# A change to a kernel

A Trainium2 kernel in raw Bass for eight cores. Each change is traced through the code before it is run; then its result is given, and at the end why.

## The inputs

From the reference program:

~~~python
D_MODEL = 1024
BATCH = 8
SEQ = 4096
DEPTH = 1
CONV_CH = 1024
CONV_WIDTH = 31
ATTN_GROUPS = ((128, 1), (512, 4), (2048, 16))
HEADS_PER_GROUP = 8
HEAD_DIM = 64
N_ATTN_HEADS = HEADS_PER_GROUP * len(ATTN_GROUPS)
ATTN_WIDTH = N_ATTN_HEADS * HEAD_DIM
SLOT_WIDTH = HEADS_PER_GROUP * HEAD_DIM
N_BRANCH = 2
D_FF = 2816
FFN_CONV_WIDTH = 3
RMS_EPS = 1e-6
LN_EPS = 1e-5
MASK_VALUE = -1e30
SPLIT_SIZES = (CONV_CH, CONV_CH, ATTN_WIDTH, ATTN_WIDTH, ATTN_WIDTH)
IN_WIDTH = sum(SPLIT_SIZES) + N_BRANCH * D_MODEL
def setup_inputs(seed: int = 0) -> dict:
    key = jax.random.key(seed)
    ks = jax.random.split(key, 17)
    f32 = jnp.float32
    def nrm(k, shape, scale):
        return jax.random.normal(k, shape, f32) * scale
    return {
        "x": jax.random.normal(ks[0], (BATCH, SEQ, D_MODEL), f32),
        "norm_mix_g": 1.0 + nrm(ks[1], (DEPTH, D_MODEL), 0.05),
        "w_in": nrm(ks[2], (DEPTH, D_MODEL, IN_WIDTH), D_MODEL ** -0.5),
        "b_gate": nrm(ks[3], (DEPTH, N_BRANCH * D_MODEL), 0.01),
        "conv_dw_w": nrm(ks[4], (DEPTH, CONV_WIDTH, CONV_CH), CONV_WIDTH ** -0.5),
        "conv_dw_b": nrm(ks[5], (DEPTH, CONV_CH), 0.01),
        "conv_ln_g": 1.0 + nrm(ks[6], (DEPTH, CONV_CH), 0.05),
        "conv_ln_b": nrm(ks[7], (DEPTH, CONV_CH), 0.01),
        "w_conv_out": nrm(ks[8], (DEPTH, CONV_CH, D_MODEL), CONV_CH ** -0.5),
        "w_attn_out": nrm(ks[9], (DEPTH, SLOT_WIDTH, D_MODEL), SLOT_WIDTH ** -0.5),
        "w_out": nrm(ks[10], (DEPTH, D_MODEL, D_MODEL), D_MODEL ** -0.5),
        "norm_ffn_g": 1.0 + nrm(ks[11], (DEPTH, D_MODEL), 0.05),
        "w_up": nrm(ks[12], (DEPTH, D_MODEL, 2 * D_FF), D_MODEL ** -0.5),
        "ffn_dw_w": nrm(ks[13], (DEPTH, FFN_CONV_WIDTH, 2 * D_FF), FFN_CONV_WIDTH ** -0.5),
        "ffn_dw_b": nrm(ks[14], (DEPTH, 2 * D_FF), 0.01),
        "w_down": nrm(ks[15], (DEPTH, D_FF, D_MODEL), D_FF ** -0.5),
        "norm_final_g": 1.0 + nrm(ks[16], (D_MODEL,), 0.05),
    }
~~~

## The kernel

This version passes the check below. Parts that the changes do not touch are left out, as marked.

~~~python
from contextlib import ExitStack
import numpy as np
import concourse.bass as bass
import concourse.mybir as mybir
from concourse.bass_utils import run_bass_kernel_spmd
F32 = mybir.dt.float32
BF16 = mybir.dt.bfloat16
I32 = mybir.dt.int32
AF = mybir.ActivationFunctionType
ALU = mybir.AluOpType
S_LEN = 4096
D = 1024
# ... lines 13 to 15 left out
V_G1, V_BGA, V_BGB, V_CB, V_LNG, V_LNB, V_G2, V_FB, V_CW, V_FW, V_N = 0, 8, 16, 24, 32, 40, 48, 56, 100, 348, 480
def cap(base, dims):
    return bass.AP(tensor=base.tensor, offset=base.offset, ap=[list(base.ap[0])] + [list(d) for d in dims])
def dap(t, offset, dims):
    return bass.AP(tensor=t, offset=offset, ap=[list(d) for d in dims])
def mm_group(e, out, pairs):
    n = len(pairs)
    ins = None
    for i, (lhsT, rhs) in enumerate(pairs):
        ins = e.matmul(out, lhsT=lhsT, rhs=rhs, start=(i == 0), stop=(i == n - 1))
    return ins
def build():
    nc = bass.Bass("TRN2", target_bir_lowering=False)
    def din(name, shape):
        return nc.dram_tensor(name, list(shape), F32, kind="ExternalInput")
# ... lines 31 to 52 left out
    act_scr = nc.dram_tensor("act_scr", [2816, S_LEN], BF16, kind="Internal")
    top = ExitStack()
    with top:
        cnt = [0]
        def sb(st, name, shape, dt):
            cnt[0] += 1
            return st.enter_context(nc.sbuf_tensor("t%d_%s" % (cnt[0], name), list(shape), dt))
        def sem(name):
            return top.enter_context(nc.semaphore(name))
        def sem_list(name, n):
            return [sem("%s%d" % (name, i)) for i in range(n)]
        ps = top.enter_context(nc.psum_tensor("ps", [128, 4096], F32))
        psb = ps.bitcast(BF16)
        def bank(k):
            return ps[:, k * 512:(k + 1) * 512]
        uT = sb(top, "uT", [128, 8, S_LEN], BF16)
        vecs = sb(top, "vecs", [128, V_N], F32)
        ident = sb(top, "ident", [128, 128], BF16)
# ... lines 71 to 76 left out
        def vcol(c, n=1):
            return vecs[:, c:c + n]
        def tr8(e, src, tb):
            ins = None
            for kc in range(8):
                ins = e.transpose(psb[:, tb * 1024 + kc * 128: tb * 1024 + (kc + 1) * 128],
# ... lines 83 to 88 left out
        with ExitStack() as st:
# ... lines 90 to 99 left out
            with nc.Block() as blk:
                @blk.sync
                def _(e):
                    e.dma_start(out=vecs[:], in_=vecs_d).then_inc(vecs_in, 16)
                    for i in range(32):
                        if i >= 4:
                            e.wait_ge(xs_p, i - 3)
                        e.dma_start(out=xt[i % 4][:], in_=x_d[i * 128:(i + 1) * 128, :]).then_inc(x_in[i % 4], 16)
                @blk.scalar
                def _(e):
                    e.wait_ge(consts, 3)
                    for i in range(32):
                        j = i % 2
                        e.wait_ge(x_in[i % 4], 16 * (i // 4 + 1))
                        if i >= 1:
                            e.wait_ge(std_a, i)
                        e.activation(out=junk[:], in_=xt[i % 4][:], func=AF.Square,
                                     accum_out=ssq[j][:]).then_inc(sq_a, 1)
                        e.wait_ge(sq_a, i + 1)
                        if i >= 2:
                            e.wait_ge(rstd_v, i - 1)
                        e.activation(out=std[j][:], in_=ssq[j][:], func=AF.Sqrt, bias=eps6[:],
                                     scale=1.0 / D).then_inc(std_a, 1)
                @blk.gpsimd
                def _(e):
                    e.iota(iot[:, 0:128], [[-1, 128]], base=0, channel_multiplier=1).then_inc(iota_p, 1)
                    e.wait_ge(ident_v, 2)
                    e.iota(iot[:], [[-1, 448]], base=192, channel_multiplier=1).then_inc(iota_p, 1)
                    for i in range(32):
                        j = i % 2
                        e.wait_ge(rstd_v, i + 1)
                        if i >= 2:
                            e.wait_ge(tr_t, i - 1)
                        e.tensor_scalar(out=xs[j][:], in0=xt[i % 4][:], scalar1=rstd[j][:], scalar2=1.0,
                                        op0=ALU.mult, op1=ALU.mult).then_inc(xs_p, 1)
                @blk.vector
                def _(e):
# ... lines 137 to 164 left out
                def _(e):
                    e.wait_ge(ident_v, 2)
                    for i in range(32):
                        e.wait_ge(xs_p, i + 1)
                        if i >= 2:
                            e.wait_ge(uT_v, i - 1)
                        tr8(e, xs[i % 2], i % 2).then_inc(tr_t, 1)
# ... lines 172 to 177 left out
        with ExitStack() as st:
# ... lines 179 to 184 left out
            A_, G_, Y_ = (0, 1), (2, 3), (4, 5, 6)
# ... lines 186 to 188 left out
            zero_v, dg_v, z_v, tap_v = sem("zero_v"), sem("dg_v"), sem("z_v"), sem("tap_v")
            a_t, g_t, y_t = sem("a_t"), sem("g_t"), sem("y_t")
# ... lines 191 to 195 left out
            with nc.Block() as blk:
                @blk.gpsimd
                def _(e):
                    for c in range(8):
                        b = c % 2
                        if c >= 2:
                            e.wait_ge(a_t, (c - 1) * 8)
                        e.dma_start(out=wa[b][:], in_=w_a_d[c]).then_inc(wa_in[b], 16)
                        if c >= 2:
                            e.wait_ge(g_t, (c - 1) * 8)
                        e.dma_start(out=wg[b][:], in_=w_g_d[c]).then_inc(wg_in[b], 16)
                        if c == 2:
                            for q in range(2):
                                e.dma_start(out=wco[:, 4 * q:4 * q + 4], in_=w_co_d[:, 4 * q:4 * q + 4]).then_inc(wco_in, 16)
                            for q in range(2):
                                e.dma_start(out=wgA[:, 4 * q:4 * q + 4], in_=w_gA_d[:, 4 * q:4 * q + 4]).then_inc(wgA_in, 16)
                        if c == 4:
                            for q in range(4):
                                e.dma_start(out=wv[:, 2 * q:2 * q + 2], in_=w_v_d[:, 2 * q:2 * q + 2]).then_inc(wv_in, 16)
                @blk.tensor
                def _(e):
                    for c in range(8):
                        b = c % 2
                        for step in range(10):
                            if step < 8:
# ... lines 221 to 223 left out
                                tsl = slice(tt * 512, (tt + 1) * 512)
# ... lines 225 to 246 left out
                def _(e):
                    for c in range(8):
                        b = c % 2
                        for step in range(10):
                            if step < 8:
                                n = c * 8 + step
                                k = step % 2
                                e.wait_ge(g_t, n + 1)
                                if n >= 2:
                                    e.wait_ge(z_v, n - 1)
                                e.activation(out=sg[k][:], in_=bank(G_[k]), func=AF.Sigmoid).then_inc(sg_a, 1)
                            ct = step - 2
                            if ct >= 0:
                                m = c * 8 + ct
                                e.wait_ge(tap_v, NV * (m + 1))
                                if c >= 2 and ct == 0:
                                    e.wait_ge(y_out[b], 16 * (c // 2))
                                e.activation(out=yb[b][:, ct * 512:(ct + 1) * 512], in_=bank(Y_[ct % 3]),
                                             func=AF.Identity, bias=vcol(V_CB + c)).then_inc(yb_a, 1)
                @blk.vector
                def _(e):
# ... lines 268 to 300 left out
                def _(e):
                    for c in range(8):
                        b = c % 2
                        e.wait_ge(yb_a, 8 * (c + 1))
                        e.dma_start(out=y_scr.ap()[c * 128:(c + 1) * 128, :], in_=yb[b][:]).then_inc(y_out[b], 16)
                    for b in range(2):
                        e.wait_ge(y_out[b], 64)
                    e.wait_ge(wco_in, 32)
                    e.wait_ge(wgA_in, 32)
                    e.wait_ge(wv_in, 64)
        mA_out = sem("mA_out")
        v_out = sem_list("v_out", 2)
        with ExitStack() as st:
# ... lines 314 to 329 left out
            m_t, q_t, v_t, c_t, ga_t = sem("m_t"), sem("q_t"), sem("v_t"), sem("c_t"), sem("ga_t")
# ... lines 331 to 339 left out
            with nc.Block() as blk:
                @blk.sync
                def _(e):
# ... lines 343 to 367 left out
                def _(e):
                    for tt in range(8):
                        b = tt % 2
                        e.wait_ge(y_in[b], 16 * (tt // 2 + 1))
                        if tt >= 1:
                            e.wait_ge(q_t, tt)
                        e.tensor_tensor(out=ysq[:], in0=yt[b][:], in1=yt[b][:], op=ALU.mult).then_inc(ysq_p, 1)
                        e.wait_ge(mean_v, tt + 1)
                        if tt >= 1:
                            e.wait_ge(silu_a, 8 * tt)
                        e.tensor_tensor(out=tnF[:], in0=yt[b][:], in1=cap(mean[:, 0:1], [[0, 8], [1, 512]]),
                                        op=ALU.subtract).then_inc(sub_p, 1)
                        e.wait_ge(rstd_a, tt + 1)
                        e.wait_ge(sub_p, tt + 1)
                        e.tensor_tensor(out=tnF[:], in0=tnF[:], in1=cap(rstd[:, 0:1], [[0, 8], [1, 512]]),
                                        op=ALU.mult).then_inc(mul_p, 1)
                @blk.tensor
                def _(e):
                    e.wait_ge(set_v, 3)
                    for tt in range(9):
# ... lines 388 to 405 left out
                        if tt >= 1:
                            sb_ = sT[(tt - 1) % 2]
                            tsl = slice((tt - 1) * 512, tt * 512)
                            e.wait_ge(silu_a, 8 * tt)
                            for dc in range(8):
# ... lines 411 to 415 left out
                                mm_group(e, bank(C_[k]), [(wco[:, kc, dsl], sb_[:, kc, :])
                                                          for kc in range(8)]).then_inc(c_t, 1)
                                if u >= 2:
                                    e.wait_ge(ga_a, u - 1)
                                mm_group(e, bank(GA_[k]), [(wgA[:, kc, dsl], uT[:, kc, tsl])
                                                           for kc in range(8)]).then_inc(ga_t, 1)
                @blk.scalar
                def _(e):
                    for tt in range(9):
                        b = tt % 2
                        if tt < 8:
                            e.wait_ge(var_v, tt + 1)
                            e.activation(out=var[:], in_=var[:], func=AF.Ln, bias=eps5[:], scale=1.0).then_inc(ln_a, 1)
# ... lines 429 to 431 left out
                            e.activation(out=rstd[:], in_=var[:], func=AF.Exp, scale=-0.5).then_inc(rstd_a, 1)
                            for i in range(4 * tt, 4 * tt + 4):
                                u = 3 * i + 1
                                e.wait_ge(v_t, u + 1)
# ... lines 436 to 439 left out
                                e.activation(out=vt[i % 2][:, 8:16, 0:64], in_=v_psum(u),
                                             func=AF.Identity).then_inc(vt_a, 1)
                        if tt >= 1:
                            for dc in range(8):
# ... lines 444 to 448 left out
                                e.activation(out=ga[k][:], in_=bank(GA_[k]), func=AF.Sigmoid,
                                             bias=vcol(V_BGA + dc)).then_inc(ga_a, 1)
                        if tt < 8:
# ... lines 452 to 454 left out
                            for c in range(8):
                                e.activation(out=sT[b][:, c, :], in_=tnF[:, c, :], func=AF.Silu, bias=vcol(V_LNB + c),
                                             scale=vcol(V_LNG + c)).then_inc(silu_a, 1)
                @blk.vector
                def _(e):
# ... lines 460 to 463 left out
                    for tt in range(9):
                        if tt < 8:
# ... lines 466 to 472 left out
                            e.tensor_tensor(out=var[:], in0=mean[:], in1=mean[:], op=ALU.mult).then_inc(msq_v, 1)
# ... lines 474 to 476 left out
                            for i in range(4 * tt, 4 * tt + 4):
                                for n in (0, 2):
                                    u = 3 * i + n
                                    e.wait_ge(v_t, u + 1)
# ... lines 481 to 483 left out
                        if tt >= 1:
                            for dc in range(8):
# ... lines 486 to 491 left out
                                e.tensor_tensor(out=mA[:, dc, :], in0=bank(C_[k]), in1=ga[k][:],
                                                op=ALU.mult).then_inc(mA_v, 1)
        stW1.close()
        at_out = sem("at_out")
        with ExitStack() as st:
            qT = [sb(st, "qT%d" % i, [128, S_LEN], BF16) for i in range(2)]
            kT = [sb(st, "kT%d" % i, [128, S_LEN], BF16) for i in range(2)]
# ... lines 499 to 506 left out
            osum = sb(st, "osum", [128, 2, S_LEN], F32)
            at = sb(st, "at", [128, S_LEN], BF16)
# ... lines 509 to 558 left out
            vone_p = sem("vone_p")
            q_t, k_t, s_t, o_t = sem("q_t2"), sem("k_t2"), sem("s_t2"), sem("o_t2")
            q_a, p_a, ef_a, ef0_a, rl_a, rq_a = sem("q_a2"), sem("p_a2"), sem("ef_a"), sem("ef0_a"), sem("rl_a"), sem("rq_a")
            k_v, p_v, o_v, e_v, e0_v, at_v = sem("k_v2"), sem("p_v2"), sem("o_v2"), sem("e_v"), sem("e0_v"), sem("at_v")
            def norm_due(n):
                return n >= 4 and n % 3 == 1
            with nc.Block() as blk:
                @blk.gpsimd
                def _(e):
                    for n, (p, g) in enumerate(seq):
                        b = n % 2
                        if n >= 2:
                            e.wait_ge(q_t, 8 * (n - 1))
                        e.dma_start(out=wq[b][:], in_=w_q_d[4 * g + p]).then_inc(wq_in[b], 16)
                        if n >= 2:
                            e.wait_ge(k_t, 8 * (n - 1))
                        e.dma_start(out=wk[b][:], in_=w_k_d[4 * g + p]).then_inc(wk_in[b], 16)
                        if n < 2:
                            e.memset(vb[b][:], 1.0).then_inc(vone_p, 1)
                @blk.sync
                def _(e):
# ... lines 580 to 616 left out
                def _(e):
                    def proj(n):
                        b = n % 2
                        for tt in range(8):
                            tsl = slice(tt * 512, (tt + 1) * 512)
# ... lines 622 to 628 left out
                            mm_group(e, bank(QK_[0]), [(wq[b][:, kc, :], uT[:, kc, tsl])
                                                       for kc in range(8)]).then_inc(q_t, 1)
                            if tt >= 1 or n >= 1:
                                e.wait_ge(k_v, 8 * n + tt)
                            mm_group(e, bank(QK_[1]), [(wk[b][:, kc, :], uT[:, kc, tsl])
                                                       for kc in range(8)]).then_inc(k_t, 1)
                    def front(n, g, c, kb, u):
# ... lines 636 to 640 left out
                        for h in range(2):
                            hp = slice(64 * h, 64 * h + 64)
                            ins = e.matmul(ps[0:KP, bks[h] * 512: bks[h] * 512 + N], lhsT=kT[b][hp, koff:koff + KP],
                                           rhs=qT[b][hp, qoff:qoff + N], start=True, stop=True)
                        ins.then_inc(s_t, 1)
                    def back(n, g, c, kb, u):
# ... lines 647 to 652 left out
                        if g == 2:
# ... lines 654 to 657 left out
                            for h in range(2):
                                ins = e.matmul(ps[0:128, bk * 512 + h * 256: bk * 512 + h * 256 + 256],
                                               lhsT=vb[b][:, 2 * c + kb, h, :], rhs=pt[:, h * 256:(h + 1) * 256],
                                               start=(kb == 0 and h == 0), stop=True, skip_group_check=True)
                            ins.then_inc(o_t, 1)
# ... lines 663 to 668 left out
                        for h in range(2):
                            vl = vb[b][0:KP, base + kb, h, :]
                            if kb >= 1:
                                nq = kb - 1
                                col = OB_[(nq // 2) % 2] * 512 + h * 256 + (nq % 2) * 128
                                ins = e.matmul(ps[0:128, col:col + 128], lhsT=vl, rhs=pt[0:KP, h * N: h * N + 128],
                                               start=False, stop=True, skip_group_check=True)
                            if kb <= nb - 1:
                                nq = kb
                                col = OB_[(nq // 2) % 2] * 512 + h * 256 + (nq % 2) * 128
                                ins = e.matmul(ps[0:128, col:col + 128], lhsT=vl, rhs=pt[0:KP, h * N + N - 128: h * N + N],
                                               start=(nq % 2 == 0 and h == 0), stop=True, skip_group_check=True)
                        ins.then_inc(o_t, 1)
# ... lines 682 to 699 left out
                def _(e):
                    def norm_tile(p, tt):
                        tsl = slice(tt * 512, (tt + 1) * 512)
                        for h in range(2):
# ... lines 704 to 706 left out
                            e.activation(out=rl[64:128, :], in_=osum[64:128, h, tsl], func=AF.Ln).then_inc(rl_a, 1)
# ... lines 708 to 710 left out
                            e.activation(out=rq[h][0:64, :], in_=rl[64:128, :], func=AF.Exp, scale=-1.0).then_inc(rq_a, 1)
                    def proj(n):
# ... lines 713 to 715 left out
                        for h in range(2):
                            head = 8 * g + 2 * p + h
                            slope = 2.0 ** (-(head + 1) / 3.0)
                            for j, (Et, c0) in enumerate(e_views(n)):
# ... lines 720 to 722 left out
                                e.activation(out=Ef[:], in_=DW[:, c0:c0 + 256], func=AF.Exp, scale=-slope * r).then_inc(ef_a, 1)
                            if g != 2:
# ... lines 725 to 727 left out
                                e.activation(out=Ef0[:], in_=DW[:, 192:320], func=AF.Exp, scale=-slope * r).then_inc(ef0_a, 1)
# ... lines 729 to 731 left out
                        for tt in range(8):
                            if r == 1:
                                qo, qi = qT[b][:, tt * 512:(tt + 1) * 512], bank(QK_[0])
                            else:
                                qo = cap(qT[b][:, tt * ni: tt * ni + 1], [[L, r], [1, ni]])
                                qi = cap(ps[:, QK_[0] * 512: QK_[0] * 512 + 1], [[1, r], [r, ni]])
                            e.wait_ge(q_t, 8 * n + tt + 1)
                            e.activation(out=qo, in_=qi, func=AF.Identity, scale=0.125).then_inc(q_a, 1)
# ... lines 740 to 744 left out
                    for n in range(NSEQ):
# ... lines 746 to 749 left out
                        for i in range(len(bl) + LAG):
                            if i < len(bl):
# ... lines 752 to 757 left out
                                e.activation(out=cap(pT[u % NSLOT][0:KP, 0:1], [[N, 2], [1, N]]),
                                             in_=cap(ps[0:KP, bks[0] * 512: bks[0] * 512 + 1], [[512, 2], [1, N]]),
# ... lines 760 to 766 left out
                def _(e):
                    def norm_tile(p, tt):
                        tsl = slice(tt * 512, (tt + 1) * 512)
                        for h in range(2):
# ... lines 771 to 774 left out
                            e.tensor_tensor(out=at[64 * h:64 * h + 64, tsl], in0=osum[0:64, h, tsl], in1=rq[h][0:64, :],
                                            op=ALU.mult).then_inc(at_v, 1)
                    def proj(n):
# ... lines 778 to 780 left out
                        for h in range(2):
                            for j, (Et, c0) in enumerate(e_views(n)):
                                e.wait_ge(ef_a, NEV[n] + h * len(e_views(n)) + j + 1)
                                e.tensor_tensor(out=Et[:, h, :], in0=Ef[:], in1=VW[:, c0:c0 + 256], op=ALU.mult).then_inc(e_v, 1)
                            if g != 2:
                                e.wait_ge(ef0_a, NE0[n] + h + 1)
                                e.tensor_tensor(out=E0[b][:, h, :], in0=Ef0[:], in1=VW[:, 192:320],
                                                op=ALU.mult).then_inc(e0_v, 1)
# ... lines 789 to 791 left out
                        for tt in range(8):
                            if r == 1:
                                ko, ki = kT[b][:, tt * 512:(tt + 1) * 512], bank(QK_[1])
                            else:
                                ko = cap(kT[b][:, tt * ni: tt * ni + 1], [[L, r], [1, ni]])
                                ki = cap(ps[:, QK_[1] * 512: QK_[1] * 512 + 1], [[1, r], [r, ni]])
# ... lines 798 to 802 left out
                    for n in range(NSEQ):
# ... lines 804 to 811 left out
                        for i in range(len(bl) + LAG):
                            if i < len(bl):
# ... lines 814 to 816 left out
                                ptv = cap(pT[u % NSLOT][0:KP, 0:1], [[N, 2], [1, N]])
# ... lines 818 to 824 left out
                                e.tensor_tensor(out=ptv, in0=ptv, in1=ee, op=ALU.mult).then_inc(p_v, 1)
                            if i >= LAG:
# ... lines 827 to 832 left out
                                if g == 2:
                                    dst = cap(osum[0:128, 0, c:c + 1], [[S_LEN, 2], [r, 256]])
                                    src = bank(bk)
                                else:
                                    G2 = kb // 2 - 1
                                    dst = cap(osum[0:128, 0, 256 * G2 * r + c: 256 * G2 * r + c + 1], [[S_LEN, 2], [r, 256]])
                                    src = cap(ps[0:128, bk * 512: bk * 512 + 1], [[256, 2], [1, 256]])
# ... lines 840 to 845 left out
                                else:
                                    e.wait_ge(o_v, 16 * n)
                                    e.tensor_tensor(out=dst, in0=dst, in1=src, op=ALU.add).then_inc(o_v, 1)
# ... lines 849 to 852 left out
        with ExitStack() as st:
# ... lines 854 to 868 left out
            AO_, GB_, H_, TB_ = (0, 1), (2, 3), 4, (6, 7)
            wgB_in, wao_in, wo_in = sem("wgB_in"), sem("wao_in"), sem("wo_in")
            mA_in, at_in, x3_in = sem_list("mA_in", 2), sem_list("at_in", 2), sem_list("x3_in", 2)
            gb_t, ao_t, h_t, tr_t = sem("gb_t"), sem("ao_t"), sem("h_t"), sem("tr3_t")
            gb_a, sq_a = sem("gb_a"), sem("sq3_a")
            tm_v, h_v, xs_v, uT_v = sem("tm_v"), sem("h_v"), sem("xs3_v"), sem("uT3_v")
            mg_p, std_p, rstd_p = sem("mg_p"), sem("std_p"), sem("rstd_p")
            with nc.Block() as blk:
                @blk.sync
                def _(e):
                    def load_a(tt):
# ... lines 880 to 882 left out
                        e.dma_start(out=mAt[b][:], in_=dap(mA_scr, tt * 512, [[S_LEN, 128], [128 * S_LEN, 8], [1, 512]])
# ... lines 884 to 886 left out
                        e.dma_start(out=att[b][:], in_=dap(attn_scr, tt * 512, [[S_LEN, 128], [128 * S_LEN, 4], [1, 512]])
# ... lines 888 to 906 left out
                def _(e):
# ... lines 908 to 913 left out
                    def merge(tt, dc):
# ... lines 915 to 921 left out
                        e.tensor_tensor(out=mg[b][:, dc, :], in0=tm[u % 2][:], in1=mAt[b][:, dc, :],
                                        op=ALU.add).then_inc(mg_p, 1)
                    for dc in range(8):
                        merge(0, dc)
                    for i in range(32):
# ... lines 927 to 934 left out
                        e.tensor_scalar(out=std[k][:], in0=ssq[k][:], scalar1=1.0 / D, scalar2=1e-6, op0=ALU.mult,
                                        op1=ALU.add).then_inc(std_p, 1)
# ... lines 937 to 941 left out
                def _(e):
                    def gates(tt, dc):
                        u = tt * 8 + dc
                        b = tt % 2
                        tsl = slice(tt * 512, (tt + 1) * 512)
                        k = dc % 2
                        dsl = slice(dc * 128, (dc + 1) * 128)
# ... lines 949 to 952 left out
                        mm_group(e, bank(GB_[k]), [(wgBt[:, kc, dsl], uT[:, kc, tsl]) for kc in range(8)]).then_inc(gb_t, 1)
# ... lines 954 to 959 left out
                        mm_group(e, bank(AO_[k]), [(wao[:, kc, dsl], att[b][:, kc, :]) for kc in range(4)]).then_inc(ao_t, 1)
# ... lines 961 to 968 left out
                    for i in range(32):
# ... lines 970 to 977 left out
                        for half in range(2):
                            ins = mm_group(e, bank(H_ + half), [(mg[tt % 2][:, kc, j * 128:(j + 1) * 128],
                                                                 wo[:, kc, half * 512:(half + 1) * 512]) for kc in range(8)])
                        ins.then_inc(h_t, 1)
# ... lines 982 to 985 left out
                def _(e):
                    def gate(u):
# ... lines 988 to 990 left out
                        e.activation(out=gb[u % 2][:], in_=bank(GB_[u % 2]), func=AF.Sigmoid,
                                     bias=vcol(V_BGB + u % 8)).then_inc(gb_a, 1)
# ... lines 993 to 1007 left out
                def _(e):
                    def gated(u):
# ... lines 1010 to 1013 left out
                        e.tensor_tensor(out=tm[u % 2][:], in0=bank(AO_[u % 2]), in1=gb[u % 2][:], op=ALU.mult).then_inc(tm_v, 1)
# ... lines 1015 to 1017 left out
                            e.wait_ge(gb_t, 8 * (i // 4 + 1))
                        norm_to_uT(e, i, TB_[i % 2], V_G2).then_inc(uT_v, 1)
                    for u in range(8):
                        gated(u)
                    for i in range(32):
                        tt, j = i // 4, i % 4
                        k = i % 2
                        if tt + 1 < 8:
                            gated(8 * (tt + 1) + 2 * j)
                            gated(8 * (tt + 1) + 2 * j + 1)
                        e.wait_ge(h_t, i + 1)
                        e.wait_ge(x3_in[k], 16 * (i // 2 + 1))
                        if i >= 2:
                            e.wait_ge(h_out[k], 16 * (i // 2))
                            e.wait_ge(sq_a, i - 1)
                            e.wait_ge(xs_v, i - 1)
                        e.tensor_tensor(out=hT[k][:], in0=ps[:, H_ * 512:(H_ + 2) * 512], in1=xt[k][:],
                                        op=ALU.add).then_inc(h_v, 1)
                        e.wait_ge(rstd_p, i + 1)
                        if i >= 2:
                            e.wait_ge(tr_t, i - 1)
                        e.tensor_scalar(out=xs[k][:], in0=hT[k][:], scalar1=rstd[k][:], scalar2=None,
                                        op0=ALU.mult).then_inc(xs_v, 1)
                        if i >= 2:
                            back(i - 2)
                    back(30)
                    back(31)
        stW4 = ExitStack()
        wd = sb(stW4, "wd", [128, 22, 1024], BF16)
        actt0 = sb(stW4, "actt0", [128, 22, 512], BF16)
        NPRE = 20
        wd_in, act0_in = sem("wd_in"), sem("act0_in")
        ab_out = sem_list("ab_out", 2)
# ... lines 1051 to 1184 stand in the diff
                        b = i % 2
                        if i == 21:
                            e.wait_ge(ab_out[0], 160)
                            e.wait_ge(ab_out[1], 160)
                            for q in range(2):
# ... lines 1190 to 1196 stand in the diff
                    e.wait_ge(wd_in, 176)
                    e.wait_ge(act0_in, 32)
        with ExitStack() as st:
            gF = sb(st, "gFb", [128, D], F32)
            actt = [actt0, sb(st, "actt1", [128, 22, 512], BF16)]
            ht = [sb(st, "ht%d" % i, [128, D], F32) for i in range(2)]
            h2 = [sb(st, "h2%d" % i, [128, D], F32) for i in range(2)]
            ot = [sb(st, "ot%d" % i, [128, D], F32) for i in range(2)]
            junk = sb(st, "junk5", [128, D], BF16)
            ssq = [sb(st, "ssq5%d" % i, [128, 1], F32) for i in range(2)]
            std = [sb(st, "std5%d" % i, [128, 1], F32) for i in range(2)]
            rstd = [sb(st, "rstd5%d" % i, [128, 1], F32) for i in range(2)]
            gF_in = sem("gF_in")
            act_in, ht_in, ot_out = sem_list("act_in", 2), sem_list("ht_in", 2), sem_list("ot_out", 2)
            d_t, h2_v, rstd_v, ot_v, sq_a, std_a = (sem("d_t"), sem("h2_v"), sem("rstd5_v"), sem("ot_v"), sem("sq5_a"),
                                                    sem("std5_a"))
            with nc.Block() as blk:
                @blk.sync
                def _(e):
                    def load_act(tt):
                        b = tt % 2
                        if tt == 0:
                            e.dma_start(out=actt[0][:, NPRE:22],
                                        in_=dap(act_scr, NPRE * 128 * S_LEN, [[S_LEN, 128], [128 * S_LEN, 22 - NPRE], [1, 512]])
                                        ).then_inc(act_in[0], 16)
                            return
                        if tt >= 2:
                            e.wait_ge(d_t, 4 * (tt - 1))
                        for q in range(2):
                            e.dma_start(out=actt[b][:, 11 * q:11 * q + 11],
                                        in_=dap(act_scr, 11 * q * 128 * S_LEN + tt * 512,
                                                [[S_LEN, 128], [128 * S_LEN, 11], [1, 512]])).then_inc(act_in[b], 16)
                    def load_h(i):
                        if i < 32:
                            if i >= 2:
# ... lines 1232 to 1248 left out
                def _(e):
                    for i in range(32):
                        tt, j = i // 4, i % 4
                        b = tt % 2
                        hb = (i % 4) * 2
                        if j == 0:
                            e.wait_ge(act_in[b], 32 * (tt // 2 + 1) - (16 if b == 0 else 0))
                        if i >= 4:
                            e.wait_ge(h2_v, i - 3)
                        for half in range(2):
                            ins = mm_group(e, bank(hb + half), [(actt[b][:, kc, j * 128:(j + 1) * 128],
                                                                 wd[:, kc, half * 512:(half + 1) * 512]) for kc in range(22)])
                        ins.then_inc(d_t, 1)
                @blk.vector
                def _(e):
                    e.wait_ge(gF_in, 16)
                    for i in range(32):
                        k = i % 2
                        hb = (i % 4) * 2
                        e.wait_ge(d_t, i + 1)
                        e.wait_ge(ht_in[k], 16 * (i // 2 + 1))
                        if i >= 2:
                            e.wait_ge(sq_a, i - 1)
                            e.wait_ge(ot_v, i - 1)
                        e.tensor_tensor(out=h2[k][:], in0=ps[:, hb * 512:(hb + 2) * 512], in1=ht[k][:],
                                        op=ALU.add).then_inc(h2_v, 1)
                        e.wait_ge(std_a, i + 1)
                        e.reciprocal(out=rstd[k][:], in_=std[k][:]).then_inc(rstd_v, 1)
                        e.wait_ge(rstd_v, i + 1)
                        if i >= 2:
                            e.wait_ge(ot_out[k], 16 * (i // 2))
                        e.scalar_tensor_tensor(out=ot[k][:], in0=h2[k][:], scalar=rstd[k][:], in1=gF[:], op0=ALU.mult,
                                               op1=ALU.mult).then_inc(ot_v, 1)
                @blk.scalar
                def _(e):
                    for i in range(32):
                        k = i % 2
                        e.wait_ge(h2_v, i + 1)
                        if i >= 1:
                            e.wait_ge(std_a, i)
                        e.activation(out=junk[:], in_=h2[k][:], func=AF.Square, accum_out=ssq[k][:]).then_inc(sq_a, 1)
                        e.wait_ge(sq_a, i + 1)
                        if i >= 2:
                            e.wait_ge(rstd_v, i - 1)
                        e.activation(out=std[k][:], in_=ssq[k][:], func=AF.Sqrt, bias=eps6[:],
                                     scale=1.0 / D).then_inc(std_a, 1)
        stW4.close()
    return nc
def _prep_weights(inp):
# ... lines 1298 to 1305 left out
    def v128(v):
        return np.ascontiguousarray(np.asarray(v, f).reshape(-1, 128).T)
# ... lines 1308 to 1319 left out
    vecs[:, V_FB:V_FB + 44] = v128(inp["ffn_dw_b"][0])
    vecs[:, V_CW:V_CW + 248] = cw.reshape(31, 8, 128).transpose(2, 1, 0).reshape(128, 248)
    vecs[:, V_FW:V_FW + 132] = fw.reshape(3, 44, 128).transpose(2, 1, 0).reshape(128, 132)
# ... lines 1323 to 1339 left out
def kernel(**inputs):
# ... lines 1341 to 1349 left out
    return np.stack([np.asarray(r["out"], np.float32).reshape(S_LEN, D) for r in res.results], axis=0)
~~~

## The check

Each version is built for the chip and then run in the instruction-level simulator with its race detector on. The run must end, and the outputs must be finite and agree with the reference within bounds. A version can fail by a data race, a semaphore race, a deadlock, NaN or inf, wrong values, a read of memory that it has not written, or a refusal by the build. The simulator fills memory that was never written with NaN and refuses most reads of bytes that still belong to an earlier tile. The race detector takes semaphore waits and drains, with what follows from them, as order. Queue order serves between TensorE's matmuls and transposes, except in the row-tile case below; on another engine it does not order a compute instruction's write after an earlier compute instruction's read, whatever the distance. It also counts as data races, when nothing orders them, two engines on one PSUM bank and 32-partition quadrant, reads included; two matmuls from different row tiles of one tiling mode into one bank and quadrant; and two Pool instructions in which different Q7 cores both read or both write the same 16 partitions, the cores being counted from each operand's start partition. A wait on an engine's compute instruction covers its earlier compute instructions. Most reads of SBUF or PSUM bytes last written under another tensor's name are refused, padding included.

## Change 1, to the kernel above

~~~diff
--- before.py
+++ after.py
@@ -1051,134 +1051,123 @@
         with ExitStack() as st:
             wua = [sb(st, "wua%d" % i, [128, 8, 128], BF16) for i in range(2)]
             wuv = [sb(st, "wuv%d" % i, [128, 8, 128], BF16) for i in range(2)]
-            dga = [sb(st, "dga%d" % i, [128, 3, 128], BF16) for i in range(2)]
-            dgv = [sb(st, "dgv%d" % i, [128, 3, 128], BF16) for i in range(2)]
-            ua = [sb(st, "ua%d" % i, [128, S_LEN + 2], BF16) for i in range(2)]
-            uv = [sb(st, "uv%d" % i, [128, S_LEN + 2], BF16) for i in range(2)]
-            sa = [sb(st, "sa%d" % i, [128, 512], F32) for i in range(2)]
+            ua = sb(st, "ua", [128, S_LEN + 2], BF16)
+            uv = sb(st, "uv", [128, S_LEN + 2], BF16)
+            ca = sb(st, "ca", [128, S_LEN], F32)
+            cv = sb(st, "cv", [128, S_LEN], F32)
+            sa = [sb(st, "sa%d" % i, [128, 1025], F32) for i in range(2)]
             ab = [sb(st, "ab%d" % i, [128, S_LEN], BF16) for i in range(2)]
-            A_, V_, CA_, CV_ = (0, 1), (2, 3), (4, 5), (6, 7)
+            NT = 88
             wua_in, wuv_in = sem_list("wua_in", 2), sem_list("wuv_in", 2)
-            a_t, v_t, ca_t, cv_t = sem("a_t4"), sem("v_t4"), sem("ca_t"), sem("cv_t")
-            ua_a, sa_a = sem("ua_a"), sem("sa_a")
-            zero_v, dga_v, dgv_v, uv_v, ca_v, cv_v, ab_v = (sem("zero4_v"), sem("dga_v"), sem("dgv_v"), sem("uv_v"),
-                                                            sem("ca_v"), sem("cv_v"), sem("ab_v"))
-            def upto(i, t):
-                return i * 8 + min(t, 7) + 1
+            a_t, v_t = sem("a_t4"), sem("v_t4")
+            ua_a, ca_a, uv_a, cv_a, sa_a = sem("ua_a"), sem("ca_a"), sem("uv_a"), sem("cv_a"), sem("sa_a")
+            zero_v, al_v, ar_v, vl_v, vr_v, ab_v = (sem("zero4_v"), sem("al_v"), sem("ar_v"), sem("vl_v"), sem("vr_v"),
+                                                    sem("ab_v"))
+            def banks2(b0):
+                return ps[:, b0 * 512:(b0 + 2) * 512]
+            def conv_cols(T):
+                return (0 if T == 0 else 1024 * T - 1), (4096 if T == 3 else 1024 * T + 1023)
             with nc.Block() as blk:
                 @blk.gpsimd
                 def _(e):
                     for i in range(22):
                         b = i % 2
                         if i >= 2:
-                            e.wait_ge(a_t, 8 * (i - 1))
+                            e.wait_ge(a_t, 4 * (i - 1))
                         e.dma_start(out=wua[b][:], in_=w_ua_d[i]).then_inc(wua_in[b], 16)
                         if i >= 2:
-                            e.wait_ge(v_t, 8 * (i - 1))
+                            e.wait_ge(v_t, 4 * (i - 1))
                         e.dma_start(out=wuv[b][:], in_=w_uv_d[i]).then_inc(wuv_in[b], 16)
                         if i == 2:
                             for q in range(11):
                                 e.dma_start(out=wd[:, 2 * q:2 * q + 2], in_=w_d_d[:, 2 * q:2 * q + 2]).then_inc(wd_in, 16)
                 @blk.tensor
                 def _(e):
-                    for i in range(22):
+                    for n in range(NT):
+                        i, T = n // 4, n % 4
                         b = i % 2
-                        for step in range(10):
-                            if step < 8:
-                                tt = step
-                                n = 8 * i + tt
-                                k = tt % 2
-                                tsl = slice(tt * 512, (tt + 1) * 512)
-                                if tt == 0:
-                                    e.wait_ge(wua_in[b], 16 * (i // 2 + 1))
-                                if n >= 2:
-                                    e.wait_ge(ua_a, n - 1)
-                                mm_group(e, bank(A_[k]), [(wua[b][:, kc, :], uT[:, kc, tsl]) for kc in range(8)]).then_inc(a_t, 1)
-                                if tt == 0:
-                                    e.wait_ge(wuv_in[b], 16 * (i // 2 + 1))
-                                if n >= 2:
-                                    e.wait_ge(uv_v, n - 1)
-                                mm_group(e, bank(V_[k]), [(wuv[b][:, kc, :], uT[:, kc, tsl]) for kc in range(8)]).then_inc(v_t, 1)
-                            ct = step - 2
-                            if ct >= 0:
-                                m = 8 * i + ct
-                                k = ct % 2
-                                if ct == 0:
-                                    e.wait_ge(dga_v, i + 1)
-                                    e.wait_ge(dgv_v, i + 1)
-                                e.wait_ge(ua_a, upto(i, ct + 1))
-                                if m >= 2:
-                                    e.wait_ge(sa_a, m - 1)
-                                mm_group(e, bank(CA_[k]), [(dga[b][:, kk, :], ua[b][:, ct * 512 + kk: ct * 512 + kk + 512])
-                                                           for kk in range(2)]).then_inc(ca_t, 1)
-                                e.wait_ge(uv_v, upto(i, ct + 1))
-                                if m >= 2:
-                                    e.wait_ge(ab_v, m - 1)
-                                mm_group(e, bank(CV_[k]), [(dgv[b][:, kk, :], uv[b][:, ct * 512 + kk: ct * 512 + kk + 512])
-                                                           for kk in range(2)]).then_inc(cv_t, 1)
+                        b0 = 4 * (n % 2)
+                        if T == 0:
+                            e.wait_ge(wua_in[b], 16 * (i // 2 + 1))
+                        if n >= 2:
+                            e.wait_ge(ca_a, n - 1)
+                        for half in range(2):
+                            tsl = slice(T * 1024 + half * 512, T * 1024 + (half + 1) * 512)
+                            ins = mm_group(e, bank(b0 + half), [(wua[b][:, kc, :], uT[:, kc, tsl]) for kc in range(8)])
+                        ins.then_inc(a_t, 1)
+                        if T == 0:
+                            e.wait_ge(wuv_in[b], 16 * (i // 2 + 1))
+                        if n >= 2:
+                            e.wait_ge(cv_a, n - 1)
+                        for half in range(2):
+                            tsl = slice(T * 1024 + half * 512, T * 1024 + (half + 1) * 512)
+                            ins = mm_group(e, bank(b0 + 2 + half), [(wuv[b][:, kc, :], uT[:, kc, tsl]) for kc in range(8)])
+                        ins.then_inc(v_t, 1)
                 @blk.scalar
                 def _(e):
-                    e.wait_ge(zero_v, 4)
-                    for i in range(22):
-                        b = i % 2
-                        for step in range(10):
-                            if step < 8:
-                                tt = step
-                                n = 8 * i + tt
-                                e.wait_ge(a_t, n + 1)
-                                if i >= 2:
-                                    e.wait_ge(ca_v, upto(i - 2, tt + 1))
-                                e.activation(out=ua[b][:, 1 + tt * 512: 1 + (tt + 1) * 512], in_=bank(A_[tt % 2]),
-                                             func=AF.Identity).then_inc(ua_a, 1)
-                            ct = step - 2
-                            if ct >= 0:
-                                m = 8 * i + ct
-                                k = ct % 2
-                                e.wait_ge(ca_v, m + 1)
-                                if m >= 2:
-                                    e.wait_ge(ab_v, m - 1)
-                                e.activation(out=sa[k][:], in_=bank(CA_[k]), func=AF.Silu, bias=vcol(V_FB + i)).then_inc(sa_a, 1)
+                    def silu(n):
+                        c0, c1 = conv_cols(n % 4)
+                        e.wait_ge(ar_v, n + 1)
+                        if n >= 2:
+                            e.wait_ge(ab_v, n - 1)
+                        e.activation(out=sa[n % 2][:, 0:c1 - c0], in_=ca[:, c0:c1], func=AF.Silu).then_inc(sa_a, 1)
+                    e.wait_ge(zero_v, 2)
+                    for n in range(NT):
+                        i, T = n // 4, n % 4
+                        b0 = 4 * (n % 2)
+                        csl = slice(T * 1024, (T + 1) * 1024)
+                        usl = slice(T * 1024 + 1, (T + 1) * 1024 + 1)
+                        e.wait_ge(a_t, n + 1)
+                        if n >= 4:
+                            e.wait_ge(ar_v, n - 2)
+                        e.activation(out=ua[:, usl], in_=banks2(b0), func=AF.Identity).then_inc(ua_a, 1)
+                        if n >= 4:
+                            e.wait_ge(sa_a, n - 2)
+                        e.activation(out=ca[:, csl], in_=banks2(b0), func=AF.Identity, bias=vcol(V_FB + i),
+                                     scale=vcol(V_FW + i * 3 + 1)).then_inc(ca_a, 1)
+                        e.wait_ge(v_t, n + 1)
+                        if n >= 4:
+                            e.wait_ge(vr_v, n - 2)
+                        e.activation(out=uv[:, usl], in_=banks2(b0 + 2), func=AF.Identity).then_inc(uv_a, 1)
+                        if n >= 4:
+                            e.wait_ge(ab_v, n - 2)
+                        e.activation(out=cv[:, csl], in_=banks2(b0 + 2), func=AF.Identity, bias=vcol(V_FB + 22 + i),
+                                     scale=vcol(V_FW + (22 + i) * 3 + 1)).then_inc(cv_a, 1)
+                        if n >= 1:
+                            silu(n - 1)
+                    silu(NT - 1)
                 @blk.vector
                 def _(e):
-                    for b in range(2):
-                        e.memset(ua[b][:], 0.0).then_inc(zero_v, 1)
-                        e.memset(uv[b][:], 0.0).then_inc(zero_v, 1)
-                    e.wait_ge(zero_v, 4)
-                    for i in range(22):
-                        b = i % 2
-                        if i >= 2:
-                            e.wait_ge(ca_t, 8 * (i - 1))
-                            e.wait_ge(cv_t, 8 * (i - 1))
-                        e.tensor_tensor(out=dga[b][:], in0=cap(ident[:, 0:1], [[0, 3], [1, 128]]),
-                                        in1=cap(vcol(V_FW + i * 3), [[1, 3], [0, 128]]), op=ALU.mult).then_inc(dga_v, 1)
-                        e.tensor_tensor(out=dgv[b][:], in0=cap(ident[:, 0:1], [[0, 3], [1, 128]]),
-                                        in1=cap(vcol(V_FW + (22 + i) * 3), [[1, 3], [0, 128]]), op=ALU.mult).then_inc(dgv_v, 1)
-                        for step in range(10):
-                            if step < 8:
-                                tt = step
-                                n = 8 * i + tt
-                                e.wait_ge(v_t, n + 1)
-                                e.tensor_copy(out=uv[b][:, 1 + tt * 512: 1 + (tt + 1) * 512], in_=bank(V_[tt % 2])).then_inc(uv_v, 1)
-                            ct = step - 2
-                            if ct >= 0:
-                                m = 8 * i + ct
-                                k = ct % 2
-                                e.wait_ge(ca_t, m + 1)
-                                e.scalar_tensor_tensor(out=bank(CA_[k]), in0=ua[b][:, ct * 512 + 2: ct * 512 + 514],
-                                                       scalar=vcol(V_FW + i * 3 + 2), in1=bank(CA_[k]), op0=ALU.mult,
-                                                       op1=ALU.add).then_inc(ca_v, 1)
-                                e.wait_ge(cv_t, m + 1)
-                                e.wait_ge(uv_v, upto(i, ct + 1))
-                                e.scalar_tensor_tensor(out=bank(CV_[k]), in0=uv[b][:, ct * 512 + 2: ct * 512 + 514],
-                                                       scalar=vcol(V_FW + (22 + i) * 3 + 2), in1=bank(CV_[k]), op0=ALU.mult,
-                                                       op1=ALU.add).then_inc(cv_v, 1)
-                                e.wait_ge(sa_a, m + 1)
-                                e.wait_ge(cv_v, m + 1)
-                                if i >= 2 and ct == 0:
-                                    e.wait_ge(ab_out[b], 16 * (i // 2))
-                                e.scalar_tensor_tensor(out=ab[b][:, ct * 512:(ct + 1) * 512], in0=bank(CV_[k]),
-                                                       scalar=vcol(V_FB + 22 + i), in1=sa[k][:], op0=ALU.add,
-                                                       op1=ALU.mult).then_inc(ab_v, 1)
+                    def tap(u, c, i, n, side, done):
+                        c0, c1 = conv_cols(n % 4)
+                        k = 0 if side == 0 else 2
+                        e.scalar_tensor_tensor(out=c[:, c0:c1], in0=u[:, c0 + k:c1 + k], scalar=vcol(V_FW + i * 3 + k),
+                                               in1=c[:, c0:c1], op0=ALU.mult, op1=ALU.add).then_inc(done, 1)
+                    def product(n):
+                        c0, c1 = conv_cols(n % 4)
+                        i = n // 4
+                        e.wait_ge(sa_a, n + 1)
+                        e.wait_ge(vr_v, n + 1)
+                        if i >= 2 and n % 4 == 0:
+                            e.wait_ge(ab_out[i % 2], 16 * (i // 2))
+                        e.tensor_tensor(out=ab[i % 2][:, c0:c1], in0=sa[n % 2][:, 0:c1 - c0], in1=cv[:, c0:c1],
+                                        op=ALU.mult).then_inc(ab_v, 1)
+                    e.memset(ua[:], 0.0).then_inc(zero_v, 1)
+                    e.memset(uv[:], 0.0).then_inc(zero_v, 1)
+                    e.wait_ge(zero_v, 2)
+                    for n in range(NT):
+                        i = n // 4
+                        e.wait_ge(ca_a, n + 1)
+                        tap(ua, ca, i, n, 0, al_v)
+                        e.wait_ge(al_v, n + 1)
+                        tap(ua, ca, i, n, 1, ar_v)
+                        e.wait_ge(cv_a, n + 1)
+                        tap(uv, cv, 22 + i, n, 0, vl_v)
+                        e.wait_ge(vl_v, n + 1)
+                        tap(uv, cv, 22 + i, n, 1, vr_v)
+                        if n >= 1:
+                            product(n - 1)
+                    product(NT - 1)
                 @blk.sync
                 def _(e):
                     for i in range(22):
@@ -1190,7 +1179,7 @@
                                 e.dma_start(out=actt0[:, 10 * q:10 * q + 10],
                                             in_=dap(act_scr, 10 * q * 128 * S_LEN, [[S_LEN, 128], [128 * S_LEN, 10], [1, 512]])
                                             ).then_inc(act0_in, 16)
-                        e.wait_ge(ab_v, 8 * (i + 1))
+                        e.wait_ge(ab_v, 4 * (i + 1))
                         e.dma_start(out=act_scr.ap()[i * 128:(i + 1) * 128, :], in_=ab[b][:]).then_inc(ab_out[b], 16)
                     e.wait_ge(ab_out[0], 176)
                     e.wait_ge(ab_out[1], 176)
~~~

### Trace

1. The hunks, in order.
 - Tiles: `dga`, `dgv` go; `ua`, `uv` drop from two buffers to one; `ca`, `cv` [128, 4096] F32 are new; `sa` grows to [128, 1025] F32, two buffers; `ab`, `wua`, `wuv` stay.
 - Semaphores: `ca_t`, `cv_t`, `dga_v` and others go; `ca_a`, `uv_a`, `cv_a`, `al_v`, `ar_v`, `vl_v`, `vr_v` arrive. `banks2` and `conv_cols` are new.
 - gpsimd: weight reload waits become 4(i-1).
 - tensor: 88 tiles of 1024 columns; banks 4(n%2) to 4(n%2)+3.
 - scalar: two evacuations per operand (raw copy and centre tap with bias), then a Silu one tile late.
 - vector: side taps in SBUF, then the product one tile late.
 - sync: the `ab_v` wait becomes 4(i+1).

2. Columns. `conv_cols` gives T=0: 0..1023, T=1: 1023..2047, T=2: 2047..3071, T=3: 3071..4096 (ends exclusive), widths 1023, 1024, 1024, 1025. `sa` holds 1025, so the last fits. The taps read `u[:, c0 + k:c1 + k]` with k 0 or 2. For T=1, k=2 the last index is 2048, and the raw copy of tile 1 wrote 1025..2048. For T=3 the last index is 4097, the zero pad. Column 1023 of T=1 has its centre term from tile 0. The arithmetic is the three-tap convolution: centre weight at `i * 3 + 1`, sides at +0 and +2, bias once. Values are consistent.

3. PSUM. Tile n=2 reuses banks 0-1 after `e.wait_ge(ca_a, n - 1)`, that is ca_a >= 1: tile 0's centre evacuation, which follows the raw copy on the same engine. Banks 2-3 wait on cv_a >= 1 likewise. At n=87 both waits are for 86, tile 85, the same bank parity. ScalarE reads banks only after `a_t` or `v_t` reaches n+1. VectorE no longer touches PSUM in this block. Each matmul group fills its own bank. No bank conflict appears.

4. Is the single `ua` overwritten under a reader? At n=4 (row block 1, T=0) ScalarE writes 1..1024 after `ar_v >= 2`: right taps 0 and 1 are done, and the left taps precede them. The old readers of 1..1024 are tile 0 (0..1024) and tile 1 (from 1023), both covered. At n=7, columns 3073..4096, `ar_v >= 5` covers tiles 3 and 4. A middle trip n=46 waits for 44, so tile 43. `uv` with `vr_v` is the same. Closed.

5. Is `ca` overwritten too early? At n=4, 0..1023 are written after `sa_a >= 2`. Silu 0 reads 0..1022 and Silu 1 begins at 1023; both are done, and each followed its `ar_v`. `cv` waits `ab_v >= 2`, so products 0 and 1 are done. While VectorE updates tile n up to column 1024T+1022, ScalarE may write tile n+1 from 1024(T+1); these are disjoint. At T=3, tap n covers 3071..4095 while the next tile writes 0..1023. Closed.

6. Same-engine order on VectorE: the left tap writes `ca` in place, then `e.wait_ge(al_v, n + 1)` precedes the right tap; `vl_v` does the same for `cv`. The product of n-1 waits `sa_a` and `vr_v` for n. Reads of `ua` follow `ca_a`, incremented by a later ScalarE instruction than `ua_a`, so the wait covers the raw copy. `zero_v >= 2` orders the pads before ScalarE. `sa` slot n%2 is reused after `ab_v >= n-1`, product n-2. `ab` at i=2 waits `ab_out[0] >= 16`. Closed.

7. Deadlock. ScalarE at n=4 needs sa_a >= 2 (Silu 1, its own iteration 2), and ab_v >= 2 (product 1, VectorE iteration 2, which needs Silu 1 and ca_a, cv_a 3). All lie earlier. `silu(n - 1)` needs tap n-1, which needs ca_a n, already given; VectorE reaches it after cv_a n-1. At n=87 the tail `silu(87)` and `product(87)` close both counts at 88. Sync's last `ab_v` wait is 88; eleven stores per slot give 176. gpsimd at i=21 waits a_t >= 80, the four tiles of i=19 included. No cycle.

8. Operand rules. The side taps take bf16 and F32 SBUF inputs, both at partition 0, with an F32 [128,1] scalar, and write F32. The activations take [128,1] bias and scale, with `banks2` spanning two banks, 1024 elements, within ScalarE's 4K PSUM limit. Nothing illegal shows.

9. Space, in bytes per partition. Live in this block:
 - `uT` 8*4096*2 = 65536 (opened on `top`)
 - `vecs` 480*4 = 1920; `ident` 256
 - `wd` 22*1024*2 = 45056; `actt0` 22*512*2 = 22528
 - `wua`, `wuv` 4*2048 = 8192
 - `ua`, `uv` 2*8196 = 16392
 - `ca`, `cv` 2*16384 = 32768
 - `sa` 2*4100 = 8200
 - `ab` 2*8192 = 16384

 Running: 65536 + 1920 + 256 = 67712; +45056 = 112768; +22528 = 135296; +8192 = 143488; +16392 = 159880; +32768 = 192648; +8200 = 200848; +16384 = 217232. The left-out lines 71 to 76 (the `eps` tiles, at least) can only add.

10. What is the limit? The Trainium skill's SBUF page gives 224 KiB active on trn2 less a 16 KiB DMA-descriptor scratch, about 208 KiB usable: 229376 - 16384 = 212992. The total exceeds that by 4240 bytes before any hidden tile. Does the old version fit? Its block held `dga`, `dgv` 3072, `ua`, `uv` 32784, `sa` 4096, `ab` 16384, `wua`, `wuv` 8192 = 64528; with 135296 that is 199824, about 13 KB below the limit. The change adds 17408: `ca`, `cv` +32768 and `sa` +4104, against -16392 for halved `ua`, `uv` and -3072 for the diagonals.

11. Could something else be free? `uT` is needed by this block's matmuls; `wd` and `actt0` are entered on `stW4` before it and live through the next block; the exit of the preceding `with ExitStack() as st:` already returned its tiles. No two listed tiles alias. The scratch is in use in kind, since gpsimd issues DMAs here. Only a smaller reservation than 16 KiB would let 217232 fit.

12. Weighing. Synchronisation, indices and arithmetic hold in steps 2 to 8. The one fault is space: 217232 bytes or more against 212992, met when the `ab` buffers are allocated, before any instruction runs and on every schedule. The forecast is a build refusal for lack of SBUF; the remaining doubt is the exact size of the reservation.

Verdict before the run: the build refuses it (chance of passing: 13 in 100).

### Result

The version was refused by the build.

~~~text
AssertionError: ran out of SBUF while allocating tensor t117_ab0 (dt.bfloat16[128, 4096]); need 8192B, have 6428B (base=222916, top=229344)
  line 1332, in kernel: nc = build()
  line 1059, in build: ab = [sb(st, "ab%d" % i, [128, S_LEN], BF16) for i in range(2)]
  line 59, in sb: return st.enter_context(nc.sbuf_tensor("t%d_%s" % (cnt[0], name), list(shape), dt))
~~~

## Trying a fix

Steps 9, 10 and 12 found this fault. The base of 222916 holds 22068 bytes beyond the listed 200848; both `ab` buffers need 16384 against 6428 left, at least 9956 short. One shared `sa` and one shared `ab` free 12292, with waits retimed for sharing.

~~~diff
--- before.py
+++ after.py
@@ -1056,6 +1056,6 @@
             ca = sb(st, "ca", [128, S_LEN], F32)
             cv = sb(st, "cv", [128, S_LEN], F32)
-            sa = [sb(st, "sa%d" % i, [128, 1025], F32) for i in range(2)]
-            ab = [sb(st, "ab%d" % i, [128, S_LEN], BF16) for i in range(2)]
+            sa = [sb(st, "sa", [128, 1025], F32)] * 2
+            ab = [sb(st, "ab", [128, S_LEN], BF16)] * 2
             NT = 88
             wua_in, wuv_in = sem_list("wua_in", 2), sem_list("wuv_in", 2)
@@ -1109,6 +1109,6 @@
                         c0, c1 = conv_cols(n % 4)
                         e.wait_ge(ar_v, n + 1)
-                        if n >= 2:
-                            e.wait_ge(ab_v, n - 1)
+                        if n >= 1:
+                            e.wait_ge(ab_v, n)
                         e.activation(out=sa[n % 2][:, 0:c1 - c0], in_=ca[:, c0:c1], func=AF.Silu).then_inc(sa_a, 1)
                     e.wait_ge(zero_v, 2)
@@ -1149,6 +1149,6 @@
                         e.wait_ge(sa_a, n + 1)
                         e.wait_ge(vr_v, n + 1)
-                        if i >= 2 and n % 4 == 0:
-                            e.wait_ge(ab_out[i % 2], 16 * (i // 2))
+                        if i >= 1 and n % 4 == 0:
+                            e.wait_ge(ab_out[(i - 1) % 2], 16 * ((i + 1) // 2))
                         e.tensor_tensor(out=ab[i % 2][:, c0:c1], in0=sa[n % 2][:, 0:c1 - c0], in1=cv[:, c0:c1],
                                         op=ALU.mult).then_inc(ab_v, 1)
~~~

The block's tiles now take 69644, and it ends at 227008, below 229344 by 2336. Silu n waits for product n-1, which needs only Silu n-1 and taps already fed; the first product of row block i waits for store i-1, already issuable from `ab_v` 4i. Neither wait closes a cycle. The store counts still end at 176. What remains is a fault in the new pipeline that the refusal hid. Chance of passing: 88 in 100.

The patched version passed the check.

The patched version passed in the simulator and was not run on a chip. The patch cures the fault for the check, giving up double buffering of `sa` and `ab`: Silu n waits for product n-1, and a row block's first product for the previous store. The forecast's "needs only Silu n-1 and taps already fed" is false there: product 4 also waits for store 0. Storing `ab` per tile would also save space, untested.

## Why change 1 failed

An SBUF tile keeps its bytes from allocation until its `ExitStack` closes, and the build allocates each in turn below a fixed top; the allocator's check in the message decides. Before the change this block fitted, because its convolution sums stood in the PSUM banks `CA_` and `CV_` and no full-length F32 tile was needed.

On a chip. The build refuses this version, so no program exists and nothing reaches a chip.

The trace in hindsight. The forecast of a refusal was right; steps 9 and 10 decided it. One figure is false: step 10 puts the old version "about 13 KB below the limit". With the bytes outside its list counted, the old block ends at 221920, 7424 below the top. Step 10's excess of 4240 was stated before any hidden tile; with every byte counted, the block with both `ab` buffers ends 9984 bytes above the top.

Step 10 rested on a 16 KiB reservation. The message does not show how the unlisted 22068 bytes divide between a reservation and left-out tiles. The refusal settles step 12's doubt about whether the block fits. With the space found, the patched version passed, and no second fault appeared.

To carry over. When a change adds or enlarges SBUF tiles, add the block's bytes per partition together with every tile still open around it, and leave room for tiles not visible, before studying the synchronisation.
